# A change to a kernel

A Trainium2 kernel in Tile for eight cores. Each change is traced through the code before it is run; then its result is given, and at the end why.

## The inputs

From the reference program:

~~~python
D_MODEL = 1024
BATCH = 1
SEQ = 512
DEPTH = 2
HEAD_DIM = 64
EPS = 1e-6
NEG_INF = -1e30
GRID_W = 64
A_HEADS = 8
A_KV_HEADS = 2
A_GROUP = A_HEADS // A_KV_HEADS
Q_BLOCK = 128
ROPE_THETA = 10000.0
B_GROUPS = 3
B_HEADS_PER_GROUP = 4
B_HEADS = B_GROUPS * B_HEADS_PER_GROUP
B_WINDOWS = (128, 512, 2048)
B_DILATIONS = (1, 4, 16)
N_BUCKETS = 32
MAX_DISTANCE = 1024
C_HEADS = 8
C_HEAD_DIM = 64
C_INNER = C_HEADS * C_HEAD_DIM
C_GROUPS = 2
C_STATE = 128
C_CONV = 5
C_CHUNK = 128
A_Q = A_HEADS * HEAD_DIM
A_KV = A_KV_HEADS * HEAD_DIM
A_OUT = A_Q
B_QKV = B_HEADS * HEAD_DIM
B_OUT = B_HEADS_PER_GROUP * HEAD_DIM
C_BC = C_GROUPS * C_STATE
C_XBC = C_INNER + 2 * C_BC
N_BRANCH = 3
SPLIT_WIDTHS = (A_Q, A_KV, A_KV, A_OUT,
                B_QKV, B_QKV, B_QKV, B_OUT,
                C_INNER, C_INNER, C_BC, C_BC, C_HEADS, C_HEADS,
                N_BRANCH * D_MODEL)
D_IN_PROJ = sum(SPLIT_WIDTHS)
kernel_name = "hybrid_gated_parallel_encoder"
~~~

The reference program's inputs, by name, type and shape, before any split over the cores:

~~~text
x: bfloat16 [1, 512, 1024]
c: bfloat16 [1, 1024]
norm_w: bfloat16 [2, 1024]
w_ada: bfloat16 [2, 1024, 3072]
b_ada: bfloat16 [2, 3072]
w_in: bfloat16 [2, 1024, 8464]
b_gate: bfloat16 [2, 3072]
q_norm_a: bfloat16 [2, 64]
k_norm_a: bfloat16 [2, 64]
q_norm_b: bfloat16 [2, 64]
k_norm_b: bfloat16 [2, 64]
rel_bias: bfloat16 [32, 12]
conv_w: bfloat16 [2, 5, 1024]
conv_b: bfloat16 [2, 1024]
a_log: bfloat16 [2, 2, 8]
dt_bias: bfloat16 [2, 2, 8]
d_skip: bfloat16 [2, 8]
ssm_norm_w: bfloat16 [2, 512]
w_proj_a: bfloat16 [2, 512, 1024]
w_proj_b: bfloat16 [2, 256, 1024]
w_proj_c: bfloat16 [2, 512, 1024]
w_out: bfloat16 [2, 1024, 1024]
~~~

## The kernel

This version passes the check below. Parts that the changes do not touch are left out, as marked.

~~~python
import math
import numpy as np
import ml_dtypes
from concourse import mybir, bass
BF = mybir.dt.bfloat16
F32 = mybir.dt.float32
I32 = mybir.dt.int32
AF = mybir.ActivationFunctionType
ALU = mybir.AluOpType
AX = mybir.AxisListType
R8 = ("core_a", "core_b", "hbm")
GROUPS = [list(range(8))]
NPBF = ml_dtypes.bfloat16
EPS = 1e-6
def input_shard_spec():
    return {
        "x": (None, R8, None),
        "w_ada": (None, None, R8),
        "b_ada": (None, R8),
        "b_gate": (None, R8),
    }
def _t5_bucket(rel):
    nb, max_exact = 16, 8
    ret = np.where(rel > 0, nb, 0)
    n = np.abs(rel)
    nf = np.maximum(n, 1).astype(np.float32)
    large = max_exact + (
        np.log(nf / np.float32(max_exact)) / np.float32(math.log(1024 / max_exact)) * np.float32(nb - max_exact)
    ).astype(np.int32)
    large = np.minimum(large, nb - 1)
    return ret + np.where(n < max_exact, n, large)
def _consts():
# ... lines 33 to 61 left out
    rope = np.stack([cos, sin], 1).reshape(4, 128, 2, 64).transpose(1, 2, 0, 3)
# ... lines 63 to 71 left out
    sel = np.zeros((2, 260), np.float32)
# ... lines 73 to 77 left out
def kernel(tc, ins, outs):
    nc = tc.nc
    V, S, G, T = nc.vector, nc.scalar, nc.gpsimd, nc.tensor
    consts = {k: nc.inline_tensor(v, name="cst_" + k) for k, v in _consts().items()}
    pid = nc.sync.partition_id()
    c64 = pid * 64
    g64 = (pid & 4) * 16
    g128 = (pid & 4) * 32
# ... lines 86 to 92 left out
    with contextlib.ExitStack() as st:
        PC = st.enter_context(tc.sbuf_pool(name="const", bufs=1))
        PW = st.enter_context(tc.sbuf_pool(name="wts", bufs=1))
        PW1 = st.enter_context(tc.sbuf_pool(name="wts1", bufs=1))
        PB = st.enter_context(tc.sbuf_pool(name="work", bufs=1))
        PB2 = st.enter_context(tc.sbuf_pool(name="work2", bufs=2))
        PS = st.enter_context(tc.psum_pool(name="ps", bufs=1))
        DR = st.enter_context(tc.tile_pool(name="dr", bufs=1, space=bass.MemoryType.DRAM))
        def mm(shape=(128, 512), dt=F32):
            return PS.tile(list(shape), dt, name="mm", tag="mm", bufs=3)
        def pt(shape=(128, 512), dt=F32):
            return PS.tile(list(shape), dt, name="pt", tag="pt", bufs=2)
        def acc(shape=(128, 512), dt=F32):
            return PS.tile(list(shape), dt, name="acc", tag="acc", bufs=1)
        def sbig():
            return PS.tile([128, 1024], F32, name="sbig", tag="sbig", bufs=1)
        def cdma(name, shape, dt, eng=None):
            t = PC.tile(shape, dt, name="c_" + name)
            (eng or nc.scalar).dma_start(out=t[:], in_=consts[name][:, :])
            return t
        prm = PC.tile([80, 128], BF, name="prm")
# ... lines 114 to 116 left out
        mge, mle, ident, flip = (masks[:, i * 128:(i + 1) * 128] for i in range(4))
        xin = PB.tile([64, 1024], BF, name="xin", tag="g3")
        nc.sync.dma_start(out=xin[:], in_=ins["x"][0])
        nc.scalar.dma_start(out=prm[8:24, :], in_=ins["norm_w"].rearrange("l (k f) -> (l k) f", f=128))
        nc.scalar.dma_start(out=prm[24:30, :], in_=ins["b_ada"].rearrange("l (k f) -> (l k) f", f=128))
        wada = []
        for l in range(2):
            w = PB.tile([128, 8, 384], BF, name=f"wada{l}", tag=f"t{l}")
            wada.append(w)
        nc.sync.dma_start(out=wada[0][:], in_=ins["w_ada"][0].rearrange("(k p) n -> p k n", p=128))
        def load_win(l):
            w1 = PW.tile([128, 8, 336], BF, name="w1")
            w2 = PW.tile([128, 8, 448], BF, name="w2")
            wf = PW.tile([128, 8, 512], BF, name="wf")
            wm = PW.tile([128, 8, 384], BF, name="wm")
            def seg(dst, off, n):
                nc.sync.dma_start(
                    out=dst, in_=win[l, :, bass.ds(off, n)].rearrange("(k p) n -> p k n", p=128)
                )
            nc.sync.dma_start(
                out=w1[:, :, 320:336], in_=win[l, :, 5376:5392].rearrange("(k p) n -> p k n", p=128)
            )
            seg(w1[:, :, 0:64], c64, 64)
            seg(w1[:, :, 64:128], g64 + 512, 64)
            seg(w1[:, :, 128:192], h64 + 2048, 64)
            seg(w1[:, :, 192:256], g64 + 640, 64)
            seg(w1[:, :, 256:320], h64 + 2816, 64)
            seg(wf[:, :, 0:64], c64 + 3840, 64)
            seg(wf[:, :, 64:128], c64 + 4352, 64)
            seg(wf[:, :, 256:384], g128 + 4864, 128)
            seg(wf[:, :, 384:512], g128 + 5120, 128)
            for g in range(3):
                seg(w2[:, :, g * 64:g * 64 + 64], h64 + (1280 + 256 * g), 64)
            for g in range(1, 3):
                seg(w2[:, :, 128 + g * 64:192 + g * 64], h64 + (2048 + 256 * g), 64)
            for g in range(1, 3):
                seg(w2[:, :, 256 + g * 64:320 + g * 64], h64 + (2816 + 256 * g), 64)
            seg(wf[:, :, 128:192], c64 + 768, 64)
            seg(wf[:, :, 192:256], h64 + 3584, 64)
            seg(wm[:, :, :], pid * 384 + 5392, 384)
            return w1, w2, wf, wm
        def load_proj(l):
            wp = PW1.tile([128, 12, 1024], BF, name="wp")
            wo = PW1.tile([128, 8, 1024], BF, name="wo")
            for j in range(4):
# ... lines 162 to 165 left out
                src = ins["w_proj_b"][l].rearrange("(h j p) n -> j h p n", j=4, p=16)[j]
                for h in range(4):
                    for q in range(2):
                        o = h * 32 + q * 16
                        nc.sync.dma_start(out=wp[o:o + 16, 4 + j, :], in_=src[h])
# ... lines 171 to 174 left out
            for k in range(0, 8, 2):
# ... lines 176 to 180 left out
        W = {0: load_win(0)}
# ... lines 182 to 196 left out
        row = PC.tile([1, 266], BF, name="rowp")
        rowcb = PC.tile([1, 2, 3, 128], BF, name="rowcb")
# ... lines 199 to 208 left out
        identf = cdma("identf", [128, 128], F32)
        sel = cdma("sel", [2, 260], F32)
        ropec = cdma("rope", [128, 512], F32)
        onehot = cdma("onehot", [33, 1536], BF)
        tabs = PC.tile([33, 3], BF, name="tabs")
# ... lines 214 to 218 left out
        onesb = PC.tile([128, 512], BF, name="onesb")
        V.memset(onesb[:], 1.0)
        ones2 = PC.tile([2, 512], F32, name="ones2")
        V.memset(ones2[:], 1.0)
        nhalf = PC.tile([128, 64], F32, name="nhalf")
        V.memset(nhalf[:], -0.5)
        pT = pt((128, 80), BF)
        T.transpose(pT[:, 0:8], prm[0:8, :], ident[0:8, 0:8])
        cth = PC.tile([128, 8], F32, name="cth")
        S.activation(out=cth[:], in_=pT[:, 0:8], func=AF.Tanh, scale=0.5)
        cact = PC.tile([128, 8], BF, name="cact")
        V.scalar_tensor_tensor(out=cact[:], in0=cth[:], scalar=1.0, in1=pT[:, 0:8], op0=ALU.add, op1=ALU.mult)
        pT1 = pt((128, 80), BF)
        T.transpose(pT1[:, 0:30], prm[0:30, :], ident[0:30, 0:30])
        prmA = PC.tile([128, 30], F32, name="prmA")
        V.tensor_copy(prmA[:], pT1[:, 0:30])
        nw = prmA[:, 8:24].rearrange("p (l k) -> p l k", l=2)
        nc.sync.dma_start(out=wada[1][:], in_=ins["w_ada"][1].rearrange("(k p) n -> p k n", p=128))
        mods = PC.tile([128, 6], F32, name="mods")
        for l in range(2):
            pm = pt((128, 8))
            for j in range(3):
                for k in range(8):
                    T.matmul(pm[:, j:j + 1], lhsT=wada[l][:, k, j * 128:(j + 1) * 128], rhs=cact[:, k:k + 1],
                             start=(k == 0), stop=(k == 7))
            V.scalar_tensor_tensor(out=mods[:, 3 * l:3 * l + 3], in0=pm[:, 0:3], scalar=0.5,
                                   in1=prmA[:, 24 + 3 * l:27 + 3 * l], op0=ALU.mult, op1=ALU.add)
        def xchg(dst, src, **kw):
            with tc.collective(replica_groups=GROUPS, shared_outs=[dst], sems=1) as cc:
                inc = cc.remote_dma_broadcast_einops(dst, src, remote_sem=cc.sems[0], **kw)
                cc.wait_inc(cc.sems[0], inc, acquire=[dst])
        modg = PC.tile([128, 8, 6], F32, name="modg")
        xchg(modg[:], mods[:], repeat="R p f -> S p R f")
        mod = PC.tile([128, 2, 24], F32, name="mod")
        for l in range(2):
            V.tensor_copy(mod[:, l, :].rearrange("p (r j) -> p r j", j=3), modg[:, :, 3 * l:3 * l + 3])
        s1 = PC.tile([128, 2, 8], F32, name="s1")
        V.scalar_tensor_tensor(out=s1[:], in0=mod[:, :, 8:16], scalar=1.0, in1=nw, op0=ALU.add, op1=ALU.mult)
        hgate = PC.tile([128, 2, 8], F32, name="hgate")
        V.tensor_scalar(out=hgate[:], in0=mod[:, :, 16:24], scalar1=0.5, scalar2=None, op0=ALU.mult)
        xT = PB.tile([128, 8, 64], F32, name="xT")
        pX = pt((128, 8, 64), BF)
        for k in range(8):
            T.transpose(pX[:, k, :], xin[:, k * 128:(k + 1) * 128], ident[0:64, 0:64])
        V.tensor_copy(xT[:], pX[:])
        def rms_h(l):
            sq = PB.tile([128, 8, 64], BF, name="sqx")
            S.activation(out=sq[:], in_=xT[:], func=AF.Square)
            pr = pt((128, 64))
            for k in range(8):
                T.matmul(pr[:], lhsT=onesb[:, 0:128], rhs=sq[:, k, :], start=(k == 0), stop=(k == 7))
            ms = PB.tile([128, 64], F32, name="msx")
            V.tensor_scalar(out=ms[:], in0=pr[:], scalar1=1.0 / 1024, scalar2=EPS, op0=ALU.mult, op1=ALU.add)
            rs = PB.tile([128, 64], F32, name="rsx")
            G.tensor_tensor(out=rs[:], in0=ms[:], in1=nhalf[:, 0:64], op=ALU.pow)
            xn = PB.tile([128, 8, 64], F32, name="xn", tag="g1")
            V.tensor_tensor(out=xn[:], in0=xT[:], in1=rs[:].unsqueeze(1).to_broadcast([128, 8, 64]), op=ALU.mult)
            h = PB.tile([128, 8, 64], BF, name="hloc")
            for k in range(8):
                V.tensor_scalar(out=h[:, k, :], in0=xn[:, k, :], scalar1=s1[:, l, k:k + 1],
                                scalar2=mod[:, l, k:k + 1], op0=ALU.mult, op1=ALU.add)
            hall = PB.tile([128, 8, 512], BF, name="hall")
            xchg(hall[:], h[:], repeat="R p k t -> S p k (R t)")
            return hall
        hall = rms_h(0)
        pT2 = pt((128, 80), BF)
        T.transpose(pT2[:, 0:78], prm[0:78, :], ident[0:78, 0:78])
        prmT = PC.tile([128, 78], F32, name="prmT")
        V.tensor_copy(prmT[:], pT2[:, 0:78])
        bgh = PC.tile([128, 6], F32, name="bgh")
        V.tensor_scalar(out=bgh[:], in0=prmT[:, 30:36], scalar1=0.5, scalar2=None, op0=ALU.mult)
        wqkb = PC.tile([128, 2], F32, name="wqkb")
        V.scalar_tensor_tensor(out=wqkb[:], in0=prmT[:, 74:76], scalar=0.125, in1=prmT[:, 76:78], op0=ALU.mult, op1=ALU.mult)
        pb = mm((128, 266))
        T.matmul(pb[:], lhsT=onesb[0:1, 0:128], rhs=row[:], start=True, stop=True)
        rowb = PC.tile([128, 266], F32, name="rowb")
        V.tensor_copy(rowb[:], pb[:])
        aneg = PC.tile([128, 2, 2], F32, name="aneg")
        S.activation(out=aneg[:], in_=rowb[:, 0:4].rearrange("p (l d) -> p l d", l=2), func=AF.Exp)
        V.tensor_scalar(out=aneg[:], in0=aneg[:], scalar1=-1.0, scalar2=None, op0=ALU.mult)
        dskd = PC.tile([64, 2, 64], BF, name="dskd")
# ... lines 300 to 302 left out
        cdiag = PC.tile([128, 2, 3, 5, 128], BF, name="cdiag")
# ... lines 304 to 308 left out
        rct = PC.tile([128, 2, 4, 2, 64], BF, name="rct")
        rst = PC.tile([128, 2, 4, 2, 64], BF, name="rst")
        cosv = ropec[:, 0:256].rearrange("p (t f) -> p t f", t=4)
        sinv = ropec[:, 256:512].rearrange("p (t f) -> p t f", t=4)
        for l in range(2):
            for q in range(2):
                w = rowb[:, 10 + 128 * q + 64 * l:74 + 128 * q + 64 * l]
                ws = PB2.tile([128, 64], F32, name="ws")
                V.tensor_scalar(out=ws[:], in0=w, scalar1=(0.125 if q == 0 else 1.0), scalar2=None, op0=ALU.mult)
                G.tensor_tensor(out=rct[:, l, :, q, :], in0=cosv, in1=ws[:].unsqueeze(1).to_broadcast([128, 4, 64]), op=ALU.mult)
                wp_ = PB2.tile([128, 64], F32, name="wp_")
# ... lines 320 to 323 left out
        vsb = PC.tile([1, 1536], BF, name="vsb")
# ... lines 325 to 330 left out
        vdr = DR.tile([1, 1536], BF, name="vdr")
        nc.sync.dma_start(out=vdr[:], in_=vsb[:])
        bias = PC.tile([128, 2, 768], BF, name="biast")
        bw = PC.tile([128, 516], BF, name="bw")
        src = vdr[0:1, 0:1024]
# ... lines 336 to 342 left out
        W[1] = None
        xpad = PB.tile([64, 516], BF, name="xpad")
        bpad = PB.tile([128, 516], BF, name="bpad")
        cpad = PB.tile([128, 516], BF, name="cpad")
        for t_ in (xpad, bpad, cpad):
            V.memset(t_[:, 0:2], 0.0)
            V.memset(t_[:, 514:516], 0.0)
        yB = PB.tile([64, 512], BF, name="yB")
        V.memset(yB[:], 0.0)
        for l in range(2):
# ... lines 353 to 356 left out
            def rstd_small(ssq, n, tag):
                ms = PB2.tile([128, n], F32, name="ms" + tag)
                G.tensor_scalar(out=ms[:], in0=ssq, scalar1=1.0 / 64, scalar2=EPS, op0=ALU.mult, op1=ALU.add)
                rs = PB2.tile([128, n], F32, name="rs" + tag)
                G.tensor_tensor(out=rs[:], in0=ms[:], in1=nhalf[:, 0:n], op=ALU.pow)
                return rs
            qk = PB.tile([128, 4, 3, 64], BF, name="qk")
            vt = PB.tile([128, 4, 128], BF, name="vt")
            xdt = PB.tile([128, 4, 2], F32, name="xdt")
            for t in range(4):
# ... lines 367 to 369 left out
                sq = PB2.tile([128, 3, 64], F32, name="sqa")
                S.activation(out=sq[:], in_=ps[:, 0:192].rearrange("p (a f) -> p a f", a=3), func=AF.Square)
                ssq = PB2.tile([128, 3], F32, name="ssqa")
# ... lines 373 to 381 left out
            ab = PB.tile([128, 4, 2], F32, name="ab")
# ... lines 383 to 385 left out
            dt = PB.tile([128, 4, 2], F32, name="dt")
            V.scalar_tensor_tensor(out=dt[:], in0=xdt[:], scalar=0.0, in1=ab[:], op0=ALU.max, op1=ALU.add)
            aa = PB.tile([128, 4, 2], F32, name="aa")
# ... lines 389 to 392 left out
            csr = PB.tile([2, 512], F32, name="csr", tag="g2")
            V.tensor_tensor_scan(out=csr[:], data0=ones2[:], data1=pa[:], initial=0.0, op0=ALU.mult, op1=ALU.add)
            cs2 = PB.tile([2, 512], F32, name="cs2")
            V.scalar_tensor_tensor(out=cs2[:], in0=pa[:], scalar=sel[:, 256:257], in1=csr[:], op0=ALU.mult, op1=ALU.add)
            crf = PB.tile([128, 512], F32, name="crf")
            crb = PB.tile([128, 512], F32, name="crb")
# ... lines 399 to 407 left out
            ncf = PB.tile([128, 4], F32, name="ncf")
            cbx = PB.tile([128, 4], F32, name="cbx")
            V.tensor_scalar(out=ncf[:], in0=pct[:, :, 0], scalar1=-1.0, scalar2=None, op0=ALU.mult)
            V.tensor_copy(cbx[:], pct[:, :, 1])
            sz = PB.tile([64, 512], BF, name="sz")
            def fm(wsl, n=512):
                ps = mm()
                for k in range(8):
                    T.matmul(ps[0:wsl.shape[2], :], lhsT=wsl[:, k, :], rhs=hall[:, k, :], start=(k == 0), stop=(k == 7))
                return ps
            ps = fm(wf[:, :, 0:128])
            S.copy(out=xpad[:, 2:514], in_=ps[0:64, :])
            tz = PB.tile([128, 512], BF, name="tz")
# ... lines 421 to 426 left out
            def conv(src, a, np_, name):
                ps = mm()
                T.matmul(ps[0:np_, :], lhsT=rowcb[0:1, l, a, 0:np_], rhs=onesb[0:1, :], start=True, stop=False)
                for d in range(5):
                    T.matmul(ps[0:np_, :], lhsT=cdiag[0:np_, l, a, d, 0:np_], rhs=src[:, d:d + 512], start=False, stop=(d == 4))
                tt = PB2.tile([128, 512], F32, name="convt")
                S.activation(out=tt[0:np_, :], in_=ps[0:np_, :], func=AF.Tanh, scale=0.5)
                o = PB.tile([np_, 512], BF, name=name)
                V.scalar_tensor_tensor(out=o[:], in0=tt[0:np_, :], scalar=1.0, in1=ps[0:np_, :], op0=ALU.add, op1=ALU.mult)
                return o
# ... lines 437 to 439 left out
            qr = PB.tile([128, 4, 2, 64], BF, name="qr")
            rt = PB.tile([128, 4, 2, 64], BF, name="rt")
# ... lines 442 to 451 left out
            qaT = PB.tile([64, 512], BF, name="qaT")
            kaT = PB.tile([64, 512], BF, name="kaT")
            pq = pt((64, 2, 512), BF)
            for q in (1, 0):
                for t in range(4):
                    T.transpose(pq[:, q, t * 128:(t + 1) * 128], qr[:, t, q, :], ident)
            V.tensor_copy(kaT[:], pq[:, 1, :])
            S.copy(out=qaT[:], in_=pq[:, 0, :])
            tg = PB.tile([128, 512], BF, name="tg")
            ps = fm(wf[:, :, 128:256])
            S.activation(out=tg[:], in_=ps[:], func=AF.Tanh, scale=0.5)
            sga = PB.tile([64, 512], BF, name="sga")
            sgb = PB.tile([64, 512], BF, name="sgb")
            V.scalar_tensor_tensor(out=sga[:], in0=tg[0:64, :], scalar=1.0, in1=ps[0:64, :], op0=ALU.add, op1=ALU.mult)
            V.scalar_tensor_tensor(out=sgb[:], in0=tg[64:128, :], scalar=1.0, in1=ps[64:128, :], op0=ALU.add, op1=ALU.mult)
            hB = PB.tile([128, 8, 128, 2], BF, name="hB", tag="t0")
# ... lines 468 to 472 left out
            qkB = PB.tile([128, 2, 5, 64], BF, name="qkB")
            vB = PB.tile([128, 2, 2, 64], BF, name="vB")
            for e in range(2):
# ... lines 476 to 478 left out
                sq = PB2.tile([128, 5, 64], F32, name="sqb")
                S.activation(out=sq[:], in_=ps[:, 0:320].rearrange("p (a f) -> p a f", a=5), func=AF.Square)
                ssq = PB2.tile([128, 5], F32, name="ssqb")
# ... lines 482 to 486 left out
            kb0T = PB.tile([64, 512], BF, name="kb0T")
            qb0T = PB.tile([64, 256], BF, name="qb0T")
            kb12T = PB.tile([64, 512], BF, name="kb12T")
            qb12T = PB.tile([64, 512], BF, name="qb12T")
            pq = pt((64, 768), BF)
            for t in range(4):
                T.transpose(pq[:, t * 128:(t + 1) * 128], qk[:, t, 2, :], ident)
            for e in range(2):
                T.transpose(pq[:, 512 + e * 128:640 + e * 128], qkB[:, e, 0, :], ident)
            V.tensor_scalar(out=kb0T[:], in0=pq[:, 0:512], scalar1=wqkb[0:64, l:l + 1], scalar2=None, op0=ALU.mult)
            S.copy(out=qb0T[:], in_=pq[:, 512:768])
            pq = pt((64, 1024), BF)
            for g in range(2):
                for e in range(2):
                    o = g * 256 + e * 128
                    T.transpose(pq[:, o:o + 128], qkB[:, e, 3 + g, :], ident)
                    T.transpose(pq[:, 512 + o:640 + o], qkB[:, e, 1 + g, :], ident)
            V.tensor_scalar(out=kb12T[:], in0=pq[:, 0:512], scalar1=wqkb[0:64, l:l + 1], scalar2=None, op0=ALU.mult)
            S.copy(out=qb12T[:], in_=pq[:, 512:1024])
            def softmax_pv(s_ap, n, vblks, ydst):
                nm = PB2.tile([128, 1], F32, name="nm")
                V.tensor_reduce(out=nm[:], in_=s_ap, axis=AX.X, op=ALU.max, negate=True)
                P = PB2.tile([128, n], BF, name=f"P{n}")
                den = PB2.tile([128, 1], F32, name="den")
                S.activation(out=P[:], in_=s_ap, func=AF.Exp, bias=nm[:], accum_out=den[:])
                rd = PB2.tile([128, 1], F32, name="rd")
                V.reciprocal(out=rd[:], in_=den[:])
                dg = PB2.tile([128, 128], BF, name="dg")
                V.tensor_scalar(out=dg[:], in0=ident, scalar1=rd[:], scalar2=None, op0=ALU.mult)
                nb = n // 128
                PT = PB2.tile([128, n], BF, name=f"PT{n}")
                for b0 in range(0, nb, 4):
                    bn = min(4, nb - b0)
                    pp = pt()
                    for b in range(bn):
                        T.matmul(pp[:, b * 128:(b + 1) * 128], lhsT=P[:, (b0 + b) * 128:(b0 + b + 1) * 128], rhs=dg[:],
                                 start=True, stop=True)
                    S.copy(out=PT[:, b0 * 128:(b0 + bn) * 128], in_=pp[:, 0:bn * 128])
                for b in range(nb):
                    T.matmul(ydst, lhsT=vblks[b], rhs=PT[:, b * 128:(b + 1) * 128], start=(b == 0), stop=(b == nb - 1))
            yA = PB.tile([64, 512], BF, name="yA")
# ... lines 528 to 534 left out
            yag = PB.tile([128, 4, 64], BF, name="yag")
# ... lines 536 to 551 left out
            ybg = PB.tile([128, 4, 64], BF, name="ybg")
            xchg(ybg[:], yB[:], rearrange="R (j p) (S t) -> S (R p) j t", sizes={"p": 16, "t": 64})
            gt = PB.tile([128, 3, 512], BF, name="gt")
# ... lines 555 to 557 left out
            gg = PB.tile([128, 8, 3, 64], BF, name="gg")
            xchg(gg[:], gt[:], rearrange="R p j (S t) -> S p R j t", sizes={"t": 64})
            E = PB.tile([128, 2560], BF, name="E", tag="t1")
# ... lines 561 to 567 left out
            td = PB.tile([128, 4, 128], F32, name="td", tag="g3")
            V.tensor_tensor(out=td[:], in0=crf[:].rearrange("p (i l) -> p i l", i=4),
                            in1=ncf[:].unsqueeze(2).to_broadcast([128, 4, 128]), op=ALU.add)
            td2 = PB.tile([128, 4, 128], F32, name="td2", tag="g2")
# ... lines 572 to 574 left out
            ed = PB.tile([128, 4, 128], BF, name="ed")
            S.activation(out=ed[:], in_=td[:], func=AF.Exp)
            ds1 = PB.tile([128, 4, 128], BF, name="ds1")
            ds2 = PB.tile([128, 4, 128], BF, name="ds2")
# ... lines 579 to 587 left out
            xt = PB.tile([128, 4, 64], BF, name="xt")
            xf = PB.tile([128, 4, 64], BF, name="xf")
            xb = PB.tile([128, 4, 64], BF, name="xb")
            S.copy(out=xt[:], in_=px[:])
            dt8 = PB.tile([128, 4, 2], F32, name="dt8")
# ... lines 593 to 597 left out
            for i in range(4):
                ps = mm()
                T.matmul(ps[:], lhsT=b2[:, i * 128:(i + 1) * 128], rhs=c2[:], start=True, stop=True)
                M = PB2.tile([128, 512], BF, name="M")
# ... lines 602 to 608 left out
            yC = PB.tile([64, 512], BF, name="yC")
            V.tensor_tensor(out=yC[:], in0=py[:], in1=sz[:], op=ALU.mult)
            ycg = PB.tile([128, 4, 64], BF, name="ycg")
# ... lines 612 to 615 left out
            sqc = PB.tile([128, 4, 64], BF, name="sqc")
# ... lines 617 to 620 left out
            msc = PB.tile([128, 64], F32, name="msc")
            V.tensor_scalar(out=msc[:], in0=pr[:], scalar1=1.0 / 512, scalar2=4 * EPS, op0=ALU.mult, op1=ALU.add)
            rsc = PB.tile([128, 64], F32, name="rsc")
            G.tensor_tensor(out=rsc[:], in0=msc[:], in1=nhalf[:, 0:64], op=ALU.pow)
            gv = gg[:].rearrange("p r j t -> p (r j) t")
            gc = PB.tile([128, 8, 64], F32, name="gc", tag="g2")
# ... lines 627 to 629 left out
            for b, yg in enumerate((yag, ybg, ycg)):
# ... lines 631 to 635 left out
                m_ = PB.tile([128, 8, 64], BF, name=f"mrg{b}")
# ... lines 637 to 643 left out
            mg_ = PB.tile([128, 8, 64], BF, name="mgd")
# ... lines 645 to 650 left out
            go = PB.tile([128, 8, 64], F32, name="go", tag="g1")
# ... lines 652 to 655 left out
        xo = PB.tile([64, 1024], BF, name="xo", tag="g1")
        for hf in range(2):
            po = pt((64, 512))
            for k in range(4):
                T.transpose(po[:, k * 128:(k + 1) * 128], xT[:, hf * 4 + k, :], identf[:])
            (V.tensor_copy if hf == 0 else S.copy)(xo[:, hf * 512:(hf + 1) * 512], po[:])
        xall = PW1.tile([64, 8, 1024], BF, name="xall", tag="wp")
        xchg(xall[:], xo[:], repeat="R p f -> S p R f")
        nc.sync.dma_start(out=out[0].rearrange("(r t) f -> t r f", t=64), in_=xall[:])
~~~

## The check

Each version is built for the chip and then run in the instruction-level simulator with its race detector on. The run must end, and the outputs must be finite and agree with the reference within bounds. A version can fail by a data race, a semaphore race, a deadlock, NaN or inf, wrong values, a read of memory that it has not written, or a refusal by the build. The simulator fills memory that was never written with NaN and refuses most reads of bytes that still belong to an earlier tile. Tile gives a tile its slot at its first write; tiles of one tag take their slots in the order in which the code first writes them, while other ready work may be reordered; a deadlock over slots is found when the kernel is built.

## Change 1, to the kernel above

~~~diff
--- before.py
+++ after.py
@@ -3,6 +3,7 @@
 import ml_dtypes
 from concourse import mybir, bass
 BF = mybir.dt.bfloat16
+FH = mybir.dt.float16
 F32 = mybir.dt.float32
 I32 = mybir.dt.int32
 AF = mybir.ActivationFunctionType
@@ -69,6 +70,7 @@
     m[:, 3] = np.eye(128)[::-1]
     out["masks"] = m.reshape(128, 512).astype(NPBF)
     out["identf"] = np.eye(128, dtype=np.float32)
+    out["identh"] = np.eye(128, dtype=np.float16)
     sel = np.zeros((2, 260), np.float32)
     sel[0, 0:128] = 1.0
     sel[1, 128:256] = -1.0
@@ -115,16 +117,19 @@
         nc.sync.dma_start(out=prm[0:8, :], in_=ins["c"].rearrange("a (k f) -> (a k) f", f=128))
         masks = cdma("masks", [128, 512], BF)
         mge, mle, ident, flip = (masks[:, i * 128:(i + 1) * 128] for i in range(4))
-        xin = PB.tile([64, 1024], BF, name="xin", tag="g3")
-        nc.sync.dma_start(out=xin[:], in_=ins["x"][0])
-        nc.scalar.dma_start(out=prm[8:24, :], in_=ins["norm_w"].rearrange("l (k f) -> (l k) f", f=128))
-        nc.scalar.dma_start(out=prm[24:30, :], in_=ins["b_ada"].rearrange("l (k f) -> (l k) f", f=128))
         wada = []
         for l in range(2):
             w = PB.tile([128, 8, 384], BF, name=f"wada{l}", tag=f"t{l}")
             wada.append(w)
         nc.sync.dma_start(out=wada[0][:], in_=ins["w_ada"][0].rearrange("(k p) n -> p k n", p=128))
-        def load_win(l):
+        xin = PB.tile([64, 1024], BF, name="xin", tag="g3")
+        nc.scalar.dma_start(out=xin[:], in_=ins["x"][0])
+        nc.scalar.dma_start(out=prm[8:24, :], in_=ins["norm_w"].rearrange("l (k f) -> (l k) f", f=128))
+        nc.scalar.dma_start(out=prm[24:30, :], in_=ins["b_ada"].rearrange("l (k f) -> (l k) f", f=128))
+        epst = PC.tile([128, 2], F32, name="epst")
+        V.memset(epst[:, 0:1], EPS)
+        V.memset(epst[:, 1:2], 4 * EPS)
+        def load_win(l, gate=None):
             w1 = PW.tile([128, 8, 336], BF, name="w1")
             w2 = PW.tile([128, 8, 448], BF, name="w2")
             wf = PW.tile([128, 8, 512], BF, name="wf")
@@ -141,16 +146,20 @@
             seg(w1[:, :, 128:192], h64 + 2048, 64)
             seg(w1[:, :, 192:256], g64 + 640, 64)
             seg(w1[:, :, 256:320], h64 + 2816, 64)
-            seg(wf[:, :, 0:64], c64 + 3840, 64)
-            seg(wf[:, :, 64:128], c64 + 4352, 64)
-            seg(wf[:, :, 256:384], g128 + 4864, 128)
-            seg(wf[:, :, 384:512], g128 + 5120, 128)
+            if gate is not None:
+                V.tensor_copy(w2[0:1, 0, 0:448:64], gate.to_broadcast([1, 7]))
+                V.tensor_copy(wf[0:1, 0, 0:512:64], gate.to_broadcast([1, 8]))
+                V.tensor_copy(wm[0:1, 0, 0:1], gate)
             for g in range(3):
                 seg(w2[:, :, g * 64:g * 64 + 64], h64 + (1280 + 256 * g), 64)
             for g in range(1, 3):
                 seg(w2[:, :, 128 + g * 64:192 + g * 64], h64 + (2048 + 256 * g), 64)
             for g in range(1, 3):
                 seg(w2[:, :, 256 + g * 64:320 + g * 64], h64 + (2816 + 256 * g), 64)
+            seg(wf[:, :, 0:64], c64 + 3840, 64)
+            seg(wf[:, :, 64:128], c64 + 4352, 64)
+            seg(wf[:, :, 256:384], g128 + 4864, 128)
+            seg(wf[:, :, 384:512], g128 + 5120, 128)
             seg(wf[:, :, 128:192], c64 + 768, 64)
             seg(wf[:, :, 192:256], h64 + 3584, 64)
             seg(wm[:, :, :], pid * 384 + 5392, 384)
@@ -163,22 +172,93 @@
                     out=wp[:, j, :],
                     in_=ins["w_proj_a"][l].rearrange("(r j p) n -> j r p n", j=4, p=16)[j],
                 )
-                src = ins["w_proj_b"][l].rearrange("(h j p) n -> j h p n", j=4, p=16)[j]
-                for h in range(4):
-                    for q in range(2):
-                        o = h * 32 + q * 16
-                        nc.sync.dma_start(out=wp[o:o + 16, 4 + j, :], in_=src[h])
                 nc.sync.dma_start(
                     out=wp[:, 8 + j, :],
                     in_=ins["w_proj_c"][l].rearrange("(r j p) n -> j r p n", j=4, p=16)[j],
                 )
+            for q in range(8):
+                nc.sync.dma_start(
+                    out=wp[q * 16:q * 16 + 16, 4:8, :],
+                    in_=ins["w_proj_b"][l, (q // 2) * 64:(q // 2) * 64 + 64, :].rearrange("(j p) n -> p j n", p=16))
             for k in range(0, 8, 2):
                 nc.sync.dma_start(
                     out=wo[:, k:k + 2, :],
                     in_=ins["w_out"][l, k * 128:(k + 2) * 128, :].rearrange("(k p) n -> p k n", p=128),
                 )
             return wp, wo
-        W = {0: load_win(0)}
+        W = {}
+        stc = contextlib.ExitStack()
+        onesb = PC.tile([128, 512], BF, name="onesb")
+        V.memset(onesb[:], 1.0)
+        identf = cdma("identf", [128, 128], F32)
+        identh = cdma("identh", [128, 128], FH)
+        pT = pt((128, 80), BF)
+        T.transpose(pT[:, 0:8], prm[0:8, :], ident[0:8, 0:8])
+        cth = PC.tile([128, 8], F32, name="cth")
+        S.activation(out=cth[:], in_=pT[:, 0:8], func=AF.Tanh, scale=0.5)
+        cact = PC.tile([128, 8], BF, name="cact")
+        V.scalar_tensor_tensor(out=cact[:], in0=cth[:], scalar=1.0, in1=pT[:, 0:8], op0=ALU.add, op1=ALU.mult)
+        pT1 = pt((128, 80), BF)
+        T.transpose(pT1[:, 0:30], prm[0:30, :], ident[0:30, 0:30])
+        prmA = PC.tile([128, 30], F32, name="prmA")
+        V.tensor_copy(prmA[:], pT1[:, 0:30])
+        nw = prmA[:, 8:24].rearrange("p (l k) -> p l k", l=2)
+        modg = [PC.tile([128, 8, 3], F32, name=f"modg{l}") for l in range(2)]
+        halls = [PB.tile([128, 8, 512], FH, name=f"hall{l}") for l in range(2)]
+        ygs = [[PB.tile([128, 4, 64], BF, name=f"yg{b}{l}") for b in range(3)] for l in range(2)]
+        ggs = [PB.tile([128, 8, 3, 64], BF, name=f"gg{l}") for l in range(2)]
+        allbufs = modg + halls + ggs + [y for l in range(2) for y in ygs[l]]
+        cc = stc.enter_context(tc.collective(replica_groups=GROUPS, shared_outs=[t_[:] for t_ in allbufs], sems=len(allbufs)))
+        semi = iter(cc.sems)
+        def xchg(dst, src, **kw):
+            sem = next(semi)
+            inc = cc.remote_dma_broadcast_einops(dst, src, remote_sem=sem, **kw)
+            cc.wait_inc(sem, inc, acquire=[dst])
+        mod = PC.tile([128, 2, 24], F32, name="mod")
+        s1 = PC.tile([128, 2, 8], F32, name="s1")
+        hgate = PC.tile([128, 2, 8], F32, name="hgate")
+        def modulation(l):
+            pm = pt((128, 8))
+            for j in range(3):
+                for k in range(8):
+                    T.matmul(pm[:, j:j + 1], lhsT=wada[l][:, k, j * 128:(j + 1) * 128], rhs=cact[:, k:k + 1],
+                             start=(k == 0), stop=(k == 7))
+            mods = PC.tile([128, 3], F32, name=f"mods{l}")
+            V.scalar_tensor_tensor(out=mods[:], in0=pm[:, 0:3], scalar=0.5,
+                                   in1=prmA[:, 24 + 3 * l:27 + 3 * l], op0=ALU.mult, op1=ALU.add)
+            xchg(modg[l][:], mods[:], repeat="R p f -> S p R f")
+            m = mod[:, l, :]
+            V.tensor_copy(m.rearrange("p (r j) -> p r j", j=3), modg[l][:])
+            V.scalar_tensor_tensor(out=s1[:, l, :], in0=m[:, 8:16], scalar=1.0, in1=nw[:, l, :], op0=ALU.add, op1=ALU.mult)
+            V.tensor_scalar(out=hgate[:, l, :], in0=m[:, 16:24], scalar1=0.5, scalar2=None, op0=ALU.mult)
+        modulation(0)
+        xT = PB.tile([128, 8, 64], F32, name="xT")
+        pX = pt((128, 8, 64), BF)
+        for k in range(8):
+            T.transpose(pX[:, k, :], xin[:, k * 128:(k + 1) * 128], ident[0:64, 0:64])
+        V.tensor_copy(xT[:], pX[:])
+        def rms_h(l):
+            sq = PB.tile([128, 8, 64], BF, name="sqx")
+            S.preload_act_table_set("natural_log_exp_and_others")
+            S.activation(out=sq[:], in_=xT[:], func=AF.Square)
+            pr = pt((128, 64))
+            for k in range(8):
+                T.matmul(pr[:], lhsT=onesb[:, 0:128], rhs=sq[:, k, :], start=(k == 0), stop=(k == 7))
+            rs = PB.tile([128, 64], F32, name="rsx")
+            S.activation(out=rs[:], in_=pr[:], func=AF.Ln, scale=1.0 / 1024, bias=epst[:, 0:1])
+            S.activation(out=rs[:], in_=rs[:], func=AF.Exp, scale=-0.5)
+            xn = PB.tile([128, 8, 64], F32, name="xn", tag="g1")
+            V.tensor_tensor(out=xn[:], in0=xT[:], in1=rs[:].unsqueeze(1).to_broadcast([128, 8, 64]), op=ALU.mult)
+            h = PB.tile([128, 8, 64], FH, name="hloc")
+            for k in range(8):
+                V.tensor_scalar(out=h[:, k, :], in0=xn[:, k, :], scalar1=s1[:, l, k:k + 1],
+                                scalar2=mod[:, l, k:k + 1], op0=ALU.mult, op1=ALU.add)
+            hall = halls[l]
+            xchg(hall[:], h[:], repeat="R p k t -> S p k (R t)")
+            return hall
+        hall = rms_h(0)
+        W[0] = load_win(0, halls[0][0:1, 0, 0:1])
+        nc.sync.dma_start(out=wada[1][:], in_=ins["w_ada"][1].rearrange("(k p) n -> p k n", p=128))
         nc.scalar.dma_start(out=prm[30:36, :], in_=ins["b_gate"].rearrange("l (k f) -> (l k) f", f=128))
         spid = nc.scalar.partition_id()
         sg128 = (spid & 4) * 32
@@ -206,81 +286,19 @@
             nc.scalar.dma_start(out=rowcb[0:1, l, 0, 0:64], in_=ins["conv_b"][l:l + 1, bass.ds(spid * 64, 64)])
             nc.scalar.dma_start(out=rowcb[0:1, l, 1, :], in_=ins["conv_b"][l:l + 1, bass.ds(sg128 + 512, 128)])
             nc.scalar.dma_start(out=rowcb[0:1, l, 2, :], in_=ins["conv_b"][l:l + 1, bass.ds(sg128 + 768, 128)])
-        identf = cdma("identf", [128, 128], F32)
         sel = cdma("sel", [2, 260], F32)
-        ropec = cdma("rope", [128, 512], F32)
-        onehot = cdma("onehot", [33, 1536], BF)
+        ropec = PB.tile([128, 512], F32, name="ropec", tag="crf")
+        nc.scalar.dma_start(out=ropec[:], in_=consts["rope"][:, :])
+        onehot = PB.tile([33, 1536], BF, name="onehot", tag="gt")
+        nc.scalar.dma_start(out=onehot[:], in_=consts["onehot"][:, :])
         tabs = PC.tile([33, 3], BF, name="tabs")
         V.memset(tabs[:], -1e30)
         nc.scalar.dma_start(
             out=tabs[0:32, :],
             in_=ins["rel_bias"].rearrange("b (g h) -> b g h", g=3)[:, :, bass.ds(spid // 2, 1)].rearrange("b g h -> b (g h)"),
         )
-        onesb = PC.tile([128, 512], BF, name="onesb")
-        V.memset(onesb[:], 1.0)
         ones2 = PC.tile([2, 512], F32, name="ones2")
         V.memset(ones2[:], 1.0)
-        nhalf = PC.tile([128, 64], F32, name="nhalf")
-        V.memset(nhalf[:], -0.5)
-        pT = pt((128, 80), BF)
-        T.transpose(pT[:, 0:8], prm[0:8, :], ident[0:8, 0:8])
-        cth = PC.tile([128, 8], F32, name="cth")
-        S.activation(out=cth[:], in_=pT[:, 0:8], func=AF.Tanh, scale=0.5)
-        cact = PC.tile([128, 8], BF, name="cact")
-        V.scalar_tensor_tensor(out=cact[:], in0=cth[:], scalar=1.0, in1=pT[:, 0:8], op0=ALU.add, op1=ALU.mult)
-        pT1 = pt((128, 80), BF)
-        T.transpose(pT1[:, 0:30], prm[0:30, :], ident[0:30, 0:30])
-        prmA = PC.tile([128, 30], F32, name="prmA")
-        V.tensor_copy(prmA[:], pT1[:, 0:30])
-        nw = prmA[:, 8:24].rearrange("p (l k) -> p l k", l=2)
-        nc.sync.dma_start(out=wada[1][:], in_=ins["w_ada"][1].rearrange("(k p) n -> p k n", p=128))
-        mods = PC.tile([128, 6], F32, name="mods")
-        for l in range(2):
-            pm = pt((128, 8))
-            for j in range(3):
-                for k in range(8):
-                    T.matmul(pm[:, j:j + 1], lhsT=wada[l][:, k, j * 128:(j + 1) * 128], rhs=cact[:, k:k + 1],
-                             start=(k == 0), stop=(k == 7))
-            V.scalar_tensor_tensor(out=mods[:, 3 * l:3 * l + 3], in0=pm[:, 0:3], scalar=0.5,
-                                   in1=prmA[:, 24 + 3 * l:27 + 3 * l], op0=ALU.mult, op1=ALU.add)
-        def xchg(dst, src, **kw):
-            with tc.collective(replica_groups=GROUPS, shared_outs=[dst], sems=1) as cc:
-                inc = cc.remote_dma_broadcast_einops(dst, src, remote_sem=cc.sems[0], **kw)
-                cc.wait_inc(cc.sems[0], inc, acquire=[dst])
-        modg = PC.tile([128, 8, 6], F32, name="modg")
-        xchg(modg[:], mods[:], repeat="R p f -> S p R f")
-        mod = PC.tile([128, 2, 24], F32, name="mod")
-        for l in range(2):
-            V.tensor_copy(mod[:, l, :].rearrange("p (r j) -> p r j", j=3), modg[:, :, 3 * l:3 * l + 3])
-        s1 = PC.tile([128, 2, 8], F32, name="s1")
-        V.scalar_tensor_tensor(out=s1[:], in0=mod[:, :, 8:16], scalar=1.0, in1=nw, op0=ALU.add, op1=ALU.mult)
-        hgate = PC.tile([128, 2, 8], F32, name="hgate")
-        V.tensor_scalar(out=hgate[:], in0=mod[:, :, 16:24], scalar1=0.5, scalar2=None, op0=ALU.mult)
-        xT = PB.tile([128, 8, 64], F32, name="xT")
-        pX = pt((128, 8, 64), BF)
-        for k in range(8):
-            T.transpose(pX[:, k, :], xin[:, k * 128:(k + 1) * 128], ident[0:64, 0:64])
-        V.tensor_copy(xT[:], pX[:])
-        def rms_h(l):
-            sq = PB.tile([128, 8, 64], BF, name="sqx")
-            S.activation(out=sq[:], in_=xT[:], func=AF.Square)
-            pr = pt((128, 64))
-            for k in range(8):
-                T.matmul(pr[:], lhsT=onesb[:, 0:128], rhs=sq[:, k, :], start=(k == 0), stop=(k == 7))
-            ms = PB.tile([128, 64], F32, name="msx")
-            V.tensor_scalar(out=ms[:], in0=pr[:], scalar1=1.0 / 1024, scalar2=EPS, op0=ALU.mult, op1=ALU.add)
-            rs = PB.tile([128, 64], F32, name="rsx")
-            G.tensor_tensor(out=rs[:], in0=ms[:], in1=nhalf[:, 0:64], op=ALU.pow)
-            xn = PB.tile([128, 8, 64], F32, name="xn", tag="g1")
-            V.tensor_tensor(out=xn[:], in0=xT[:], in1=rs[:].unsqueeze(1).to_broadcast([128, 8, 64]), op=ALU.mult)
-            h = PB.tile([128, 8, 64], BF, name="hloc")
-            for k in range(8):
-                V.tensor_scalar(out=h[:, k, :], in0=xn[:, k, :], scalar1=s1[:, l, k:k + 1],
-                                scalar2=mod[:, l, k:k + 1], op0=ALU.mult, op1=ALU.add)
-            hall = PB.tile([128, 8, 512], BF, name="hall")
-            xchg(hall[:], h[:], repeat="R p k t -> S p k (R t)")
-            return hall
-        hall = rms_h(0)
         pT2 = pt((128, 80), BF)
         T.transpose(pT2[:, 0:78], prm[0:78, :], ident[0:78, 0:78])
         prmT = PC.tile([128, 78], F32, name="prmT")
@@ -306,8 +324,8 @@
                 for d in range(5):
                     i = 36 + 15 * l + 5 * a + d
                     G.tensor_scalar(out=cdiag[:, l, a, d, :], in0=ident, scalar1=prmT[:, i:i + 1], scalar2=None, op0=ALU.mult)
-        rct = PC.tile([128, 2, 4, 2, 64], BF, name="rct")
-        rst = PC.tile([128, 2, 4, 2, 64], BF, name="rst")
+        rct = PC.tile([128, 2, 4, 2, 64], FH, name="rct")
+        rst = PC.tile([128, 2, 4, 2, 64], FH, name="rst")
         cosv = ropec[:, 0:256].rearrange("p (t f) -> p t f", t=4)
         sinv = ropec[:, 256:512].rearrange("p (t f) -> p t f", t=4)
         for l in range(2):
@@ -321,7 +339,7 @@
                     V.tensor_copy(wp_[:].rearrange("p (h a f) -> p h a f", h=2, a=2)[:, :, pr_, :],
                                   ws[:].rearrange("p (h a f) -> p h a f", h=2, a=2)[:, :, 1 - pr_, :])
                 G.tensor_tensor(out=rst[:, l, :, q, :], in0=sinv, in1=wp_[:].unsqueeze(1).to_broadcast([128, 4, 64]), op=ALU.mult)
-        vsb = PC.tile([1, 1536], BF, name="vsb")
+        vsb = PB.tile([1, 1536], BF, name="vsb", tag="t0")
         for i, g in enumerate((0, 0, 1, 2)):
             n = 512 if i < 2 else 256
             o = (0, 512, 1024, 1280)[i]
@@ -355,12 +373,11 @@
             if l == 0:
                 W[1] = load_win(1)
             def rstd_small(ssq, n, tag):
-                ms = PB2.tile([128, n], F32, name="ms" + tag)
-                G.tensor_scalar(out=ms[:], in0=ssq, scalar1=1.0 / 64, scalar2=EPS, op0=ALU.mult, op1=ALU.add)
                 rs = PB2.tile([128, n], F32, name="rs" + tag)
-                G.tensor_tensor(out=rs[:], in0=ms[:], in1=nhalf[:, 0:n], op=ALU.pow)
+                S.activation(out=rs[:], in_=ssq, func=AF.Ln, scale=1.0 / 64, bias=epst[:, 0:1])
+                S.activation(out=rs[:], in_=rs[:], func=AF.Exp, scale=-0.5)
                 return rs
-            qk = PB.tile([128, 4, 3, 64], BF, name="qk")
+            qk = PB.tile([128, 4, 3, 64], FH, name="qk")
             vt = PB.tile([128, 4, 128], BF, name="vt")
             xdt = PB.tile([128, 4, 2], F32, name="xdt")
             for t in range(4):
@@ -394,7 +411,7 @@
             V.tensor_tensor_scan(out=csr[:], data0=ones2[:], data1=pa[:], initial=0.0, op0=ALU.mult, op1=ALU.add)
             cs2 = PB.tile([2, 512], F32, name="cs2")
             V.scalar_tensor_tensor(out=cs2[:], in0=pa[:], scalar=sel[:, 256:257], in1=csr[:], op0=ALU.mult, op1=ALU.add)
-            crf = PB.tile([128, 512], F32, name="crf")
+            crf = PB.tile([128, 512], F32, name="crf", tag="crf")
             crb = PB.tile([128, 512], F32, name="crb")
             pc_ = pt()
             T.matmul(pc_[:], lhsT=sel[:, 0:128], rhs=cs2[:], start=True, stop=True)
@@ -429,7 +446,7 @@
                 T.matmul(ps[0:np_, :], lhsT=rowcb[0:1, l, a, 0:np_], rhs=onesb[0:1, :], start=True, stop=False)
                 for d in range(5):
                     T.matmul(ps[0:np_, :], lhsT=cdiag[0:np_, l, a, d, 0:np_], rhs=src[:, d:d + 512], start=False, stop=(d == 4))
-                tt = PB2.tile([128, 512], F32, name="convt")
+                tt = PB2.tile([128, 512], BF, name="convt")
                 S.activation(out=tt[0:np_, :], in_=ps[0:np_, :], func=AF.Tanh, scale=0.5)
                 o = PB.tile([np_, 512], BF, name=name)
                 V.scalar_tensor_tensor(out=o[:], in0=tt[0:np_, :], scalar=1.0, in1=ps[0:np_, :], op0=ALU.add, op1=ALU.mult)
@@ -437,8 +454,8 @@
             x2 = conv(xpad, 0, 64, "x2")
             b2 = conv(bpad, 1, 128, "b2")
             c2 = conv(cpad, 2, 128, "c2")
-            qr = PB.tile([128, 4, 2, 64], BF, name="qr")
-            rt = PB.tile([128, 4, 2, 64], BF, name="rt")
+            qr = PB.tile([128, 4, 2, 64], FH, name="qr")
+            rt = PB.tile([128, 4, 2, 64], FH, name="rt")
             for t0 in (0, 2):
                 V.tensor_tensor(out=qr[:, t0:t0 + 2], in0=qk[:, t0:t0 + 2, 0:2, :], in1=rct[:, l, t0:t0 + 2], op=ALU.mult)
                 for pr_ in range(2):
@@ -449,12 +466,12 @@
                             in1=rst[:, l, t0:t0 + 2, q, :].rearrange("p t (h a f) -> p t h a f", h=2, a=2)[:, :, :, pr_, :],
                             op=ALU.mult)
                 V.tensor_tensor(out=qr[:, t0:t0 + 2], in0=qr[:, t0:t0 + 2], in1=rt[:, t0:t0 + 2], op=ALU.add)
-            qaT = PB.tile([64, 512], BF, name="qaT")
-            kaT = PB.tile([64, 512], BF, name="kaT")
-            pq = pt((64, 2, 512), BF)
+            qaT = PB.tile([64, 512], FH, name="qaT")
+            kaT = PB.tile([64, 512], FH, name="kaT")
+            pq = pt((64, 2, 512), FH)
             for q in (1, 0):
                 for t in range(4):
-                    T.transpose(pq[:, q, t * 128:(t + 1) * 128], qr[:, t, q, :], ident)
+                    T.transpose(pq[:, q, t * 128:(t + 1) * 128], qr[:, t, q, :], identh)
             V.tensor_copy(kaT[:], pq[:, 1, :])
             S.copy(out=qaT[:], in_=pq[:, 0, :])
             tg = PB.tile([128, 512], BF, name="tg")
@@ -464,13 +481,13 @@
             sgb = PB.tile([64, 512], BF, name="sgb")
             V.scalar_tensor_tensor(out=sga[:], in0=tg[0:64, :], scalar=1.0, in1=ps[0:64, :], op0=ALU.add, op1=ALU.mult)
             V.scalar_tensor_tensor(out=sgb[:], in0=tg[64:128, :], scalar=1.0, in1=ps[64:128, :], op0=ALU.add, op1=ALU.mult)
-            hB = PB.tile([128, 8, 128, 2], BF, name="hB", tag="t0")
+            hB = PB.tile([128, 8, 128, 2], FH, name="hB", tag="t0")
             hv = hall[:].bitcast(I32)
             for kh in range(2):
                 V.tensor_copy(
                     hB[:].rearrange("p k m o -> p k (m o)").bitcast(I32)[:, kh * 4:kh * 4 + 4, :],
                     hv[:, kh * 4:kh * 4 + 4, bass.ds(vj, 128, step=2)])
-            qkB = PB.tile([128, 2, 5, 64], BF, name="qkB")
+            qkB = PB.tile([128, 2, 5, 64], FH, name="qkB")
             vB = PB.tile([128, 2, 2, 64], BF, name="vB")
             for e in range(2):
                 ps = mm((128, 448))
@@ -484,23 +501,23 @@
                 S.copy(out=vB[:, e], in_=ps[:, 320:448].rearrange("p (a f) -> p a f", a=2))
                 V.tensor_tensor(out=qkB[:, e], in0=ps[:, 0:320].rearrange("p (a f) -> p a f", a=5),
                                 in1=rs[:].unsqueeze(2).to_broadcast([128, 5, 64]), op=ALU.mult)
-            kb0T = PB.tile([64, 512], BF, name="kb0T")
-            qb0T = PB.tile([64, 256], BF, name="qb0T")
-            kb12T = PB.tile([64, 512], BF, name="kb12T")
-            qb12T = PB.tile([64, 512], BF, name="qb12T")
-            pq = pt((64, 768), BF)
+            kb0T = PB.tile([64, 512], FH, name="kb0T")
+            qb0T = PB.tile([64, 256], FH, name="qb0T")
+            kb12T = PB.tile([64, 512], FH, name="kb12T")
+            qb12T = PB.tile([64, 512], FH, name="qb12T")
+            pq = pt((64, 768), FH)
             for t in range(4):
-                T.transpose(pq[:, t * 128:(t + 1) * 128], qk[:, t, 2, :], ident)
+                T.transpose(pq[:, t * 128:(t + 1) * 128], qk[:, t, 2, :], identh)
             for e in range(2):
-                T.transpose(pq[:, 512 + e * 128:640 + e * 128], qkB[:, e, 0, :], ident)
+                T.transpose(pq[:, 512 + e * 128:640 + e * 128], qkB[:, e, 0, :], identh)
             V.tensor_scalar(out=kb0T[:], in0=pq[:, 0:512], scalar1=wqkb[0:64, l:l + 1], scalar2=None, op0=ALU.mult)
             S.copy(out=qb0T[:], in_=pq[:, 512:768])
-            pq = pt((64, 1024), BF)
+            pq = pt((64, 1024), FH)
             for g in range(2):
                 for e in range(2):
                     o = g * 256 + e * 128
-                    T.transpose(pq[:, o:o + 128], qkB[:, e, 3 + g, :], ident)
-                    T.transpose(pq[:, 512 + o:640 + o], qkB[:, e, 1 + g, :], ident)
+                    T.transpose(pq[:, o:o + 128], qkB[:, e, 3 + g, :], identh)
+                    T.transpose(pq[:, 512 + o:640 + o], qkB[:, e, 1 + g, :], identh)
             V.tensor_scalar(out=kb12T[:], in0=pq[:, 0:512], scalar1=wqkb[0:64, l:l + 1], scalar2=None, op0=ALU.mult)
             S.copy(out=qb12T[:], in_=pq[:, 512:1024])
             def softmax_pv(s_ap, n, vblks, ydst):
@@ -532,7 +549,7 @@
                 softmax_pv(ps[:], 512, [vt[:, b, 0:64] for b in range(4)], py[:])
                 V.scalar_tensor_tensor(out=yA[:, t * 128:(t + 1) * 128], in0=py[:], scalar=0.5,
                                        in1=sga[:, t * 128:(t + 1) * 128], op0=ALU.mult, op1=ALU.mult)
-            yag = PB.tile([128, 4, 64], BF, name="yag")
+            yag, ybg, ycg = ygs[l]
             xchg(yag[:], yA[:], rearrange="R (j p) (S t) -> S (R p) j t", sizes={"p": 16, "t": 64})
             for e in range(2):
                 ps = sbig()
@@ -549,13 +566,12 @@
                            [vt[:, b, 64:128] for b in range(4)] + [vB[:, e, 0, :], vB[:, e, 1, :]], py[:])
                 V.scalar_tensor_tensor(out=yB[:, bass.ds(vj2 + e, 128, step=4)], in0=py[:], scalar=0.5,
                                        in1=sgb[:, bass.ds(vj2 + e, 128, step=4)], op0=ALU.mult, op1=ALU.mult)
-            ybg = PB.tile([128, 4, 64], BF, name="ybg")
             xchg(ybg[:], yB[:], rearrange="R (j p) (S t) -> S (R p) j t", sizes={"p": 16, "t": 64})
-            gt = PB.tile([128, 3, 512], BF, name="gt")
+            gt = PB.tile([128, 3, 512], BF, name="gt", tag="gt")
             for j in range(3):
                 ps = fm(wm[:, :, j * 128:(j + 1) * 128])
                 S.activation(out=gt[:, j, :], in_=ps[:], func=AF.Tanh, scale=0.5, bias=bgh[:, 3 * l + j:3 * l + j + 1])
-            gg = PB.tile([128, 8, 3, 64], BF, name="gg")
+            gg = ggs[l]
             xchg(gg[:], gt[:], rearrange="R p j (S t) -> S p R j t", sizes={"t": 64})
             E = PB.tile([128, 2560], BF, name="E", tag="t1")
             for i in range(4):
@@ -608,7 +624,6 @@
                 T.matmul(py[:, d0:d1], lhsT=xt[:, i, :], rhs=M[:, d0:d1], start=False, stop=(i == 3))
             yC = PB.tile([64, 512], BF, name="yC")
             V.tensor_tensor(out=yC[:], in0=py[:], in1=sz[:], op=ALU.mult)
-            ycg = PB.tile([128, 4, 64], BF, name="ycg")
             xchg(ycg[:], yC[:], rearrange="R (j p) (S t) -> S (R p) j t", sizes={"p": 16, "t": 64})
             for j in range(4):
                 G.tensor_scalar(out=wp[:, 8 + j, :], in0=wp[:, 8 + j, :], scalar1=prmT[:, 66 + 4 * l + j:67 + 4 * l + j],
@@ -618,10 +633,9 @@
             pr = pt((128, 64))
             for j in range(4):
                 T.matmul(pr[:], lhsT=onesb[:, 0:128], rhs=sqc[:, j, :], start=(j == 0), stop=(j == 3))
-            msc = PB.tile([128, 64], F32, name="msc")
-            V.tensor_scalar(out=msc[:], in0=pr[:], scalar1=1.0 / 512, scalar2=4 * EPS, op0=ALU.mult, op1=ALU.add)
             rsc = PB.tile([128, 64], F32, name="rsc")
-            G.tensor_tensor(out=rsc[:], in0=msc[:], in1=nhalf[:, 0:64], op=ALU.pow)
+            S.activation(out=rsc[:], in_=pr[:], func=AF.Ln, scale=1.0 / 512, bias=epst[:, 1:2])
+            S.activation(out=rsc[:], in_=rsc[:], func=AF.Exp, scale=-0.5)
             gv = gg[:].rearrange("p r j t -> p (r j) t")
             gc = PB.tile([128, 8, 64], F32, name="gc", tag="g2")
             V.scalar_tensor_tensor(out=gc[:], in0=gv[:, 16:24, :], scalar=1.0,
@@ -653,12 +667,15 @@
             V.tensor_tensor(out=xT[:], in0=xT[:], in1=go[:], op=ALU.add)
             if l == 0:
                 hall = rms_h(1)
-        xo = PB.tile([64, 1024], BF, name="xo", tag="g1")
-        for hf in range(2):
-            po = pt((64, 512))
-            for k in range(4):
-                T.transpose(po[:, k * 128:(k + 1) * 128], xT[:, hf * 4 + k, :], identf[:])
-            (V.tensor_copy if hf == 0 else S.copy)(xo[:, hf * 512:(hf + 1) * 512], po[:])
-        xall = PW1.tile([64, 8, 1024], BF, name="xall", tag="wp")
-        xchg(xall[:], xo[:], repeat="R p f -> S p R f")
-        nc.sync.dma_start(out=out[0].rearrange("(r t) f -> t r f", t=64), in_=xall[:])
+        stc.close()
+        xall = PW1.tile([64, 2, 8, 512], BF, name="xall", tag="wp")
+        xo = PB.tile([64, 2, 512], BF, name="xo", tag="g1")
+        with tc.collective(replica_groups=GROUPS, shared_outs=[xall[:]], sems=2) as c2:
+            for hf in range(2):
+                po = pt((64, 512))
+                for k in range(4):
+                    T.transpose(po[:, k * 128:(k + 1) * 128], xT[:, hf * 4 + k, :], identf[:])
+                (V.tensor_copy if hf == 0 else S.copy)(xo[:, hf, :], po[:])
+                inc = c2.remote_dma_broadcast_einops(xall[:, hf], xo[:, hf, :], remote_sem=c2.sems[hf], repeat="R p f -> S p R f")
+                c2.wait_inc(c2.sems[hf], inc, acquire=[xall[:, hf]])
+                nc.sync.dma_start(out=out[0, :, hf * 512:(hf + 1) * 512].rearrange("(r t) f -> t r f", t=64), in_=xall[:, hf])
~~~

### Trace

**Step 1. The diff, in order.**
- `FH` is float16; a new constant `identh` is added.
- `xin` moves after the `wada` tiles and loads on the scalar queue; `epst` [128, 2] F32 is added.
- `load_win` takes a `gate`, makes three small copies into `w2`, `wf`, `wm`, and moves four `wf` segments later.
- `load_proj` merges the `w_proj_b` loads into 8 DMAs.
- The prologue moves up. One collective is opened with `modg` (2), `halls` (2), `ygs` (6), `ggs` (2). `modulation(l)` replaces the loop over modulations. `rms_h` uses Ln and Exp.
- The old prologue block is removed. `ropec` goes to tag `crf`, `onehot` to `gt`, `vsb` to `t0`.
- `rct`, `rst`, `qk`, `qr`, `rt`, `hB`, `qkB` and the transposed q/k tiles become FH; `convt` becomes BF.
- `rstd_small` and `rsc` use Ln and Exp. Gathered tiles come from the lists.
- The tail closes the collective and sends `xall` in two halves with two semaphores.

**Step 2. Semaphore count.** `sems=len(allbufs)`: 2 + 2 + 2 + 6 = 12. `next(semi)` is taken once per `xchg`. Per layer the loop does yag, ybg, gg, ycg: 4, so 8 in both layers. `rms_h` is called twice, 2 more. `modulation` is called in the printed lines once: `modulation(0)`. The sum is 11, one short of 12. Each of the 11 exchanges has its own semaphore, so no wait can be met by another's increment. The count that is one short needs a resolution: which buffer gets no exchange?

**Step 3. Who calls modulation(1)?** The old code ran `for l in range(2):` over `pm`, wrote `mods[:, 3 * l:3 * l + 3]`, and after one exchange filled `mod[:, l, :]` for both layers, `s1[:]` and `hgate[:]` whole. The new function writes only slices: `m = mod[:, l, :]`, `s1[:, l, :]`, `hgate[:, l, :]`. With `modulation(0)` the writes are `mod[:, 0, 0:24]`, `s1[:, 0, 0:8]`, `hgate[:, 0, 0:8]`.

The added lines after `modulation(0)` are `xT`, `rms_h`, `hall = rms_h(0)`, `W[0] = load_win(0, ...)` and the `wada[1]` DMA, and then the unchanged `prm[30:36, :]` load. No added line calls `modulation(1)`. An unchanged left-out line cannot call it either, since the name did not exist before. The hunk offsets also agree: 22 lines become 93, moving the offset from 9 to 80, and the next hunk is -206 +286; then 81 become 19, giving 18, and the next is -306 +324. No changed line is hidden.

**Step 4. Does layer 1 read those slices?** At the end of trip l = 0 stands `if l == 0: hall = rms_h(1)`. Inside, for k = 0: `scalar1=s1[:, 1, 0:1]`, `scalar2=mod[:, 1, 0:1]`; for k = 4, column 4; for k = 7, column 7. Bytes of `s1` from 32 to 63 of each partition, and of `mod` from 96 to 127, are read. Could another line write them? `mod`, `s1` and `hgate` are `PC` tiles, whose writers were just the removed block; the new writers are in `modulation`. A left-out line that wrote `s1` is not something the old block needed. The slices are therefore unwritten at the first `V.tensor_scalar` of `rms_h(1)`.

Consequence: the values are the fill, NaN, so `h` is NaN throughout, and is broadcast to all cores. The first event is the read itself, the NaN its result. `wada[1]` is loaded and never used, and `modg[1]` stays unwritten.

**Step 5. Is anything met before that? The gate.** `halls[0][0:1, 0, 0:1]` is read after `wait_inc(..., acquire=[dst])`, so it is written. `w2[0:1, 0, 0:448:64]` has 7 elements and `wf[0:1, 0, 0:512:64]` has 8, matching the broadcasts. Each later DMA overwrites one of the columns 0, 64, ..., 448, and `wm` column 0 is overwritten by its one segment. Overlap makes Tile order the copies before the DMAs. The copies are FH to BF on the Vector engine in SBUF, which casts. No circular wait: `rms_h(0)` needs `xin`, `prm` and `wada[0]`, none of which stands behind `W[0]`.

**Step 6. Shared tags.** Tag `t0`: `wada[0]` (6144 bytes), `vsb` (3072), `hB` (4096). `wada[0]` is last read in `modulation(0)`, before `vsb`; `vsb` is read by the DMA to `vdr`, before `hB`. Tag `crf`: `ropec` is read by the `rct` and `rst` builds before the layer loop writes `crf`; both are 2048 bytes. Tag `gt`: `onehot` and `gt` are both 3072 bytes. The order of first writes follows the code, and none of these waits on a later tile in the printed lines.

**Step 7. Operands and space.** The transposes use FH input, FH `identh` and FH PSUM output, as the Trainium skill's PSUM page requires of a transpose (input dtype uncast). `pt((64, 2, 512), FH)` is 2048 bytes, one bank. Unit step and even runs keep the 2-byte pairs aligned. `T.matmul` with BF weights and FH `hall` mixes two 16-bit types; the Trainium skill does not say that this is refused, so a small risk of a build refusal stays. Also `identh` is handed over without `[:]`, unlike `identf[:]`; whether the builder accepts a tile there is not settled by printed lines. Growth is about 13 KiB (`halls` 8 KiB, `ggs` 3 KiB, `ygs` 1.5 KiB) against about 11 KiB saved by `ropec`, `onehot`, `vsb` and `convt`; net growth is small.

**Step 8. Merged loads and tail.** For q = 0, rows 0 to 63, `(j p) n -> p j n` puts row j*16 + p at partition p, column block 4 + j. For q = 1 the same rows land at partitions 16 to 31; for q = 7 rows 192 to 255 land at 112 to 127. The old loop had o = h*32 + q*16 with the same `src[h]`, so the values agree. In the tail, `xall` [64, 2, 8, 512] is 16384 bytes in the `wp` slot of 24576; each half has its own semaphore, and `acquire=[xall[:, hf]]` precedes the output DMA. `c2` shadows the convolution output after its last use. These close.

**Step 9. Activation path.** `epst[:, 0:1]` and `[:, 1:2]` are written by the two memsets before use. Ln then Exp with scale -0.5 gives the inverse root; rows summed are positive with EPS added. In-place `rs` is ordered by Tile.

**Step 10. Weighing.** The unwritten `s1[:, 1, :]` and `mod[:, 1, :]` are read on every schedule and every core, once layer 0 has finished. The mixed-dtype and bare-tile operands are only possible refusals, though a refusal would come first. NaN in the output follows from the same read, so it ranks after it. The forecast is a read of memory never written, at `rms_h(1)`.

Verdict before the run: it reads memory that it has not written, or goes out of bounds (chance of passing: 3 in 100).

### Result

The version read memory that it had not written, or went out of bounds.

~~~text
concourse.bass_interp.WorkerFailure: Worker process crashed during simulation: 1 (exit code 1), 2 (exit code 1), 3 (exit code 1), 4 (exit code 1), 5 (exit code 1), 6 (exit code 1), 7 (exit code 1), 8 (exit code 1)
Worker 1 raised RuntimeError: Attempt to read data for sbuf tensor s1_165 (id: 31) accessed memory that's uninitialized
(The other workers' errors are in this exception's `raised`, and on stderr.)
~~~

## Trying a fix

Steps 3 and 4 found this fault: `s1_165` is the `PC` tile `s1`, whose layer 1 slice only the missing `modulation(1)` would write. One call supplies `s1`, `mod` and `hgate` for layer 1; after the `wada[1]` load it precedes every reader and tag `t1`'s reuse by `E`.

~~~diff
--- before.py
+++ after.py
@@ -260,4 +260,5 @@
         W[0] = load_win(0, halls[0][0:1, 0, 0:1])
         nc.sync.dma_start(out=wada[1][:], in_=ins["w_ada"][1].rearrange("(k p) n -> p k n", p=128))
+        modulation(1)
         nc.scalar.dma_start(out=prm[30:36, :], in_=ins["b_gate"].rearrange("l (k f) -> (l k) f", f=128))
         spid = nc.scalar.partition_id()
~~~

The call fills the layer 1 slices of `mod`, `s1` and `hgate` and takes the twelfth semaphore, with `modg[1]` as its own destination. It adds one 12-byte-per-partition tile and one more use of tag `pt`, whose earlier tiles are already consumed. Space should hold. The larger risk is a fault in `rms_h(1)`, layer 1 or the two-half tail, none of which the failed run is known to have completed. Chance of passing: 86 in 100.

The patched version passed the check.

The run confirms the cause: with both layers' slices written, layer 1 and the tail complete. The patched version was not run on a chip. It cures the fault and gives up no part of the change; by the printed code, a call in trip 0, before the first write of `E`, would also do. The forecast's "takes the twelfth semaphore" is false: it takes the third, after `modulation(0)` and `rms_h(0)`, and brings the exchanges to twelve.

## Why change 1 failed

The deciding rule, that the simulator refuses a read of unwritten memory like this one of `s1`, comes from the message. Before the change, `for l in range(2):` filled both layers of `mod`, and `s1[:]` and `hgate[:]` were written whole. A chip would be harmed, as the code settles: layer 1 would use whatever those bytes hold as its scale and shift (not run).

The trace in hindsight. The forecast before the first run was right. Steps 3 and 4 decided it; step 2's count of 11 exchanges for 12 semaphores pointed there.

Step 4's NaN in `h`, "broadcast to all cores", did not come about: the simulator refused the read of `s1` and the run ended there.

Step 5 is false in "Each later DMA overwrites one of the columns": the `wf` segments `256:384` and `384:512` each cover two gate columns, 256 with 320 and 384 with 448. All gate columns are still overwritten.

Step 7 is false in "about 11 KiB saved by `ropec`, `onehot`, `vsb` and `convt`": 2048 + 3072 + 3072 + 2048 = 10240 bytes, 10 KiB.

The first run got past the build, and the patched version passes with the same lines, so the doubts over mixed 16-bit `T.matmul` operands and the bare `identh` are settled for the builder and simulator. Step 6 rested partly on left-out lines.

To carry over. When a loop over layers becomes a function that writes one layer's slice, list its calls and match each slice to its first reader; a semaphore count larger than the number of exchanges can point to a missing call.
